# A change to a kernel

A Trainium2 kernel in raw Bass. Each change is traced through the code before it is run; then its result is given, and at the end why.

## The inputs

From the reference program:

~~~python
D_MODEL = 2048
BATCH = 1
SEQ = 1024
DEPTH = 1
DEC_BATCH = 8
DEC_SEQ = 16
PAST_LEN = 512
CHUNK = 64
Q_BLOCK = 128
EPS = 1e-6
D_CONV = D_MODEL // 2
CONV_WIDTH = 3
D_ATTN = D_MODEL - D_CONV
N_HEADS = 8
HEAD_DIM = D_ATTN // (2 * N_HEADS)
V_DIM = 2 * HEAD_DIM
D_PROJ = 3 * D_CONV + 3 * D_ATTN
SPLITS = (D_CONV, 2 * D_CONV, 3 * D_CONV, 3 * D_CONV + D_ATTN, 3 * D_CONV + 2 * D_ATTN)
N_GROUPS = 4
EXPERTS_PER_GROUP = 8
N_EXPERTS = N_GROUPS * EXPERTS_PER_GROUP
TOP_K = 2
D_EXPERT = 512
kernel_name = "hymba_conv_diffattn_hiermoe_stream_step"
_drawn_inputs = setup_inputs
def setup_inputs(seed: int = 0) -> dict:
    key = jax.random.key(seed)
    ks = jax.random.split(key, 24)
    nrm = lambda k, s, sc: jax.random.normal(k, s, jnp.float32) * sc
    L = DEPTH
    return {
        "x_prompt": nrm(ks[0], (BATCH, SEQ, D_MODEL), 1.0),
        "x_sample": nrm(ks[1], (DEC_BATCH, DEC_SEQ, D_MODEL), 1.0),
        "cache_k": nrm(ks[2], (L, DEC_BATCH, PAST_LEN, N_HEADS, 2, HEAD_DIM), 1.0),
        "cache_v": nrm(ks[3], (L, DEC_BATCH, PAST_LEN, N_HEADS, V_DIM), 1.0),
        "state_conv": nrm(ks[4], (L, DEC_BATCH, CONV_WIDTH - 1, D_CONV), 1.0),
        "norm_mix": 1.0 + nrm(ks[5], (L, D_MODEL), 0.02),
        "w_in": nrm(ks[6], (L, D_MODEL, D_PROJ), D_MODEL ** -0.5),
        "conv_w": nrm(ks[7], (L, CONV_WIDTH, D_CONV), CONV_WIDTH ** -0.5),
        "lambda_q1": nrm(ks[8], (L, HEAD_DIM), 0.1),
        "lambda_k1": nrm(ks[9], (L, HEAD_DIM), 0.1),
        "lambda_q2": nrm(ks[10], (L, HEAD_DIM), 0.1),
        "lambda_k2": nrm(ks[11], (L, HEAD_DIM), 0.1),
        "head_norm": 1.0 + nrm(ks[12], (L, V_DIM), 0.02),
        "w_out": nrm(ks[13], (L, D_MODEL, D_MODEL), D_MODEL ** -0.5),
        "norm_ffn": 1.0 + nrm(ks[14], (L, D_MODEL), 0.02),
        "w_router_group": nrm(ks[15], (L, D_MODEL, N_GROUPS), D_MODEL ** -0.5),
        "b_router_group": nrm(ks[16], (L, N_GROUPS), 0.01),
        "w_router_expert": nrm(ks[17], (L, D_MODEL, N_EXPERTS), D_MODEL ** -0.5),
        "b_router_expert": nrm(ks[18], (L, N_EXPERTS), 0.01),
        "w_expert_in": nrm(ks[19], (L, N_EXPERTS, D_MODEL, 2 * D_EXPERT), D_MODEL ** -0.5),
        "w_expert_out": nrm(ks[20], (L, N_EXPERTS, D_EXPERT, D_MODEL), D_EXPERT ** -0.5),
        "norm_final": 1.0 + nrm(ks[21], (D_MODEL,), 0.02),
    }
def setup_inputs(seed=0):
    import zlib
    import numpy as np
    out = dict(_drawn_inputs(seed))
    spreads = {}
    factors = {'lambda_k1': 6.625,
     'lambda_q2': 6.894,
     'head_norm': 9.5,
     'b_router_group': 15.372,
     'b_router_expert': 14.56,
     'norm_final': 7.59,
     'norm_ffn': 3.838}
    for name, (base, spread) in spreads.items():
        noise = np.random.default_rng([zlib.crc32(name.encode()), seed]).standard_normal(out[name].shape)
        drawn = base * np.exp(spread * noise) if base else spread * noise
        out[name] = __import__('jax').numpy.asarray(drawn.astype(out[name].dtype))
    for name, factor in factors.items():
        out[name] = (out[name] * factor).astype(out[name].dtype)
    return out
~~~

## The kernel

This version passes the check below. Parts that the changes do not touch are left out, as marked.

~~~python
from contextlib import ExitStack
import numpy as np
import concourse.bass as bass
from concourse import mybir
F32 = mybir.dt.float32
F32R = mybir.dt.float32r
I32 = mybir.dt.int32
U32 = mybir.dt.uint32
ALU = mybir.AluOpType
ACT = mybir.ActivationFunctionType
AX = mybir.AxisListType
ds = bass.ds
P = 128
D = 2048
# ... lines 15 to 18 left out
TOK = PROMPT + STREAMS * NEW
NT = TOK // P
KT = D // P
HALF = KT // 2
NB = 3
BLK = TOK // NB
DC = D // 2
CH = DC // P
HEADS = 8
# ... lines 28 to 33 left out
GROUPS = 4
PER = 8
EXPERTS = GROUPS * PER
TOPK = 2
DE = 512
NR = GROUPS + EXPERTS
GROUP = 2 * P
MAXG = TOPK * TOK // GROUP + EXPERTS - 1
SLOT_GROUPS = MAXG + 3
# ... lines 43 to 48 stand in the diff
        self.passed = nc.alloc_semaphore("passed")
    def sem(self, name):
        self.in_use.append(self.nc.alloc_semaphore(name))
        return self.in_use[-1]
    def clear_semaphores(self):
        self.nc.clear_and_free_semaphores(self.in_use)
        self.nc.all_engine_barrier()
        self.in_use = []
    def start_at_one(self, eng, *sems):
        for sem in sems:
            eng.sem_inc(sem, 1)
    def hold(self, eng):
# ... lines 61 to 66 stand in the diff
    with ExitStack() as mem:
        x = mem.enter_context(nc.sbuf_tensor("n_x", [P, SL, D], F32))
        g = mem.enter_context(nc.sbuf_tensor("n_g", [P, D], F32))
        ssq = mem.enter_context(nc.sbuf_tensor("n_ssq", [P, SL], F32))
        rstd = mem.enter_context(nc.sbuf_tensor("n_rstd", [P, SL], F32))
        small = mem.enter_context(nc.sbuf_tensor("n_small", [19, DC], F32))
        junk = mem.enter_context(nc.psum_tensor("n_junk", [P, D], F32))
        tp = mem.enter_context(nc.psum_tensor("n_tp", [P, 4, 512], F32))
        x_loaded = c.sems("n_x_loaded", SL)
        x_done = c.sems("n_x_done", SL)
        g_loaded, squared, ms_done = sem("n_g_loaded"), sem("n_squared"), sem("n_ms_done")
        small_loaded, small_turned, small_kept = sem("n_small_loaded"), sem("n_small_turned"), sem("n_small_kept")
        rstd_done, h_ready, turned = sem("n_rstd_done"), sem("n_h_ready"), sem("n_turned")
        hi_done, lo_done, ident0, ident_ready = sem("n_hi_done"), sem("n_lo_done"), sem("n_ident0"), sem("n_ident_ready")
# ... lines 81 to 84 left out
        with nc.Block() as block:
            @block.sync
            def _(sp):
                sp.dma_start(g[:], io.norm_mix.to_broadcast([P, D])).then_inc(g_loaded, 16)
                with sp.Fori(0, NT // SL) as i:
                    for s in range(SL):
                        sp.wait_ge(x_done[s], i + 1)
                        sp.dma_start(x[:, s, :], io.x[ds((i * SL + s) * P, P), :]).then_inc(x_loaded[s], 16)
# ... lines 93 to 96 left out
            def _(pool):
                pool.memset(c.ident[:], 0.0).then_inc(ident0, 1)
                pool.wait_ge(ident0, 1)
                pool.affine_select(out=c.ident[:], in_=c.ident[:], compare_op=ALU.not_equal, fill=1.0, base=0,
                                   pattern=[[-1, P]], channel_multiplier=1).then_inc(ident_ready, 1)
                pool.memset(c.eps[:], EPS).then_inc(ident_ready, 1)
            @block.scalar
            def _(act):
                def root(s, t):
                    act.activation(junk[:], x[:, s, :], ACT.Square, accum_out=ssq[:, s:s + 1]).then_inc(squared, 1)
                    act.wait_ge(squared, t + 1)
                    act.activation(ssq[:, s:s + 1], ssq[:, s:s + 1], ACT.Sqrt, bias=c.eps[:], scale=1.0 / D).then_inc(ms_done, 1)
                act.wait_ge(ident_ready, 2)
                act.wait_ge(x_loaded[0], 16)
                root(0, 0)
                def keep_hi(t, n):
                    for q in range(4):
                        act.wait_ge(turned, 4 * n + q + 1)
                        act.activation(hT_hi[:, 4 * q:4 * q + 4, ds(t * P, P)],
                                       tp[:, q, :].rearrange("p (a b) -> p a b", a=4), ACT.Copy).then_inc(hi_done, 1)
                with act.Fori(0, NT // SL - 1) as i:
                    for s in range(SL):
                        nx = (s + 1) % SL
                        act.wait_ge(x_loaded[nx], 16 * (i + 1 + (s == SL - 1)))
                        act.wait_ge(rstd_done, i * SL + s + 1)
                        root(nx, i * SL + s + 1)
                        keep_hi(i * SL + s, i * SL + s)
                for s in range(SL):
                    t = NT - SL + s
                    if s < SL - 1:
                        act.wait_ge(x_loaded[s + 1], 16 * (NT // SL))
                        act.wait_ge(rstd_done, t + 1)
                        root(s + 1, t + 1)
                    keep_hi(t, t)
                act.wait_ge(lam_step, 2)
                act.activation(lw[:, 2:4], lw[:, 0:2], ACT.Exp).then_inc(lam_exp, 1)
            @block.vector
            def _(dve):
                dve.wait_ge(g_loaded, 16)
                with dve.Fori(0, NT // SL) as i:
                    for s in range(SL):
                        t = i * SL + s
                        dve.wait_ge(ms_done, t + 1)
                        dve.reciprocal(rstd[:, s:s + 1], ssq[:, s:s + 1]).then_inc(rstd_done, 1)
                        dve.wait_ge(rstd_done, t + 1)
                        dve.scalar_tensor_tensor(x[:, s, :], x[:, s, :], rstd[:, s:s + 1], g[:], ALU.mult,
                                                 ALU.mult).then_inc(h_ready, 1)
                        for q in range(4):
                            dve.wait_ge(hi_done, 4 * t + q + 1)
                            dve.tensor_tensor(hT_lo[:, 4 * q:4 * q + 4, ds(t * P, P)],
                                              tp[:, q, :].rearrange("p (a b) -> p a b", a=4),
                                              hT_hi[:, 4 * q:4 * q + 4, ds(t * P, P)], ALU.subtract).then_inc(lo_done, 1)
                dve.wait_ge(small_turned, 1)
                dve.tensor_copy(c.taps[:], tp[:, 0, 0:CH * 19].rearrange("p (a b) -> p a b", a=CH)).then_inc(small_kept, 1)
                dve.wait_ge(lam_loaded, 32)
                lv = lamb[:].rearrange("p (m a) d -> p m a d", m=2)
                dve.tensor_tensor(lv[:, :, 0, :], lv[:, :, 0, :], lv[:, :, 1, :], ALU.mult).then_inc(lam_step, 1)
                dve.wait_ge(lam_step, 1)
                dve.tensor_reduce(lw[:, 0:2], lv[:, :, 0, :], AX.X, ALU.add).then_inc(lam_step, 1)
                dve.wait_ge(lam_exp, 1)
                dve.scalar_tensor_tensor(c.neglam[:], lw[:, 3:4], -LAM_INIT, lw[:, 2:3], ALU.add, ALU.subtract).then_inc(lam_step, 1)
                dve.tensor_scalar(c.hn[:], c.hn[:], 1.0 - LAM_INIT, None, ALU.mult).then_inc(lam_step, 1)
            @block.tensor
            def _(pe):
                c.start_at_one(pe, *x_done, lo_done)
                pe.wait_ge(ident_ready, 1)
                with pe.Fori(0, NT // SL) as i:
                    for s in range(SL):
                        t = i * SL + s
                        pe.wait_ge(h_ready, t + 1)
                        for q in range(4):
                            pe.wait_ge(lo_done, 4 * t + 1)
                            for j in range(4):
                                k = 4 * q + j
                                mm = pe.transpose(tp[:, q, j * P:(j + 1) * P], x[:, s, k * P:(k + 1) * P], c.ident[:])
                            mm.then_inc(turned, 1)
                        pe.wait_ge(turned, 4 * t + 4)
                        pe.sem_inc(x_done[s], 1)
                pe.wait_ge(small_loaded, 16)
                pe.wait_ge(lo_done, 4 * NT + 1)
# ... lines 177 to 179 left out
def weight_chunks(c, tag, w_raw, w_hi, w_lo):
    loaded, split = c.sems(f"{tag}_w_loaded", 2), c.sems(f"{tag}_w_split", 2)
    hi_done, half0_used = c.sem(f"{tag}_w_hi_done"), c.sem(f"{tag}_half0_used")
    z_done, z_kept = c.sems(f"{tag}_z_done", NB), c.sems(f"{tag}_z_kept", NB)
    def load(sp, n, w_cols):
        for half in range(2):
            sp.wait_ge(split[half], n + 1)
            c.hold(sp)
            sp.dma_start(w_raw[:, half * HALF:(half + 1) * HALF, :], w_cols(half)).then_inc(loaded[half], 16)
    def split_chunk(pool, n):
        for half in range(2):
# ... lines 191 to 194 left out
            pool.tensor_copy(w_hi[:, part, :], w_raw[:, part, :]).then_inc(hi_done, 1)
            pool.wait_ge(hi_done, 2 * n + half + 1)
            pool.tensor_tensor(w_lo[:, part, :], w_raw[:, part, :], w_hi[:, part, :], ALU.subtract).then_inc(split[half], 1)
# ... lines 198 to 215 left out
def phase_project(c, hT_hi, hT_lo):
    nc, io, sem = c.nc, c.io, c.sem
    NCONV = 3 * CH
    with ExitStack() as mem:
        def sb(name, shape, dt=F32):
            return mem.enter_context(nc.sbuf_tensor(name, shape, dt))
# ... lines 222 to 232 left out
        tp = mem.enter_context(nc.psum_tensor("p_tp", [P, NB, 512], F32))
        load, split_chunk, products, z_done, z_kept, first_counts = weight_chunks(c, "p", w_raw, w_hi, w_lo)
# ... lines 235 to 387 left out
def phase_attend(c, a_hi, a_lo, o_hi, o_lo):
    nc, io, sem = c.nc, c.io, c.sem
    QT = PROMPT // P
    with ExitStack() as mem:
        def sb(name, shape, dt=F32):
            return mem.enter_context(nc.sbuf_tensor(name, shape, dt))
# ... lines 394 to 402 left out
        ssq, rstd = sb("a_ssq", [P, QT]), sb("a_rstd", [P, QT])
# ... lines 404 to 411 left out
        turned, t_kept = c.sems("a_turned", 2), c.sems("a_t_kept", 2)
# ... lines 413 to 415 left out
        raw_loaded, split_hi, split_lo = sem("a_raw_loaded"), sem("a_split_hi"), sem("a_split_lo")
# ... lines 417 to 429 left out
        with nc.Block() as block:
# ... lines 431 to 584 left out
            def _(act):
# ... lines 586 to 599 left out
                def root(h):
                    act.wait_ge(sums_ready, h)
                    act.activation(ssq[:], ssq[:], ACT.Sqrt, bias=c.eps[:], scale=1.0 / VD).then_inc(root_ready, 1)
                def keep_out(h, turns=TURNS["out"]):
                    for n, at_turn in enumerate(turns):
                        bank, before = bank_use(h, at_turn)
# ... lines 606 to 628 left out
def phase_decode(c, o_hi, o_lo):
    nc, io, sem = c.nc, c.io, c.sem
# ... lines 631 to 633 left out
    with ExitStack() as mem:
        def sb(name, shape, dt=F32):
            return mem.enter_context(nc.sbuf_tensor(name, shape, dt))
# ... lines 637 to 647 left out
        ssq, rstd = sb("d_ssq", [P, HEADS]), sb("d_rstd", [P, HEADS])
# ... lines 649 to 798 left out
def phase_mix_out(c, a_hi, a_lo, o_hi, o_lo):
    nc, io, sem = c.nc, c.io, c.sem
    with ExitStack() as mem:
        def sb(name, shape, dt=F32):
            return mem.enter_context(nc.sbuf_tensor(name, shape, dt))
# ... lines 804 to 810 left out
        tp = mem.enter_context(nc.psum_tensor("m_tp", [P, NB, 512], F32))
        load, split_chunk, products, z_done, z_kept, first_counts = weight_chunks(c, "m", w_raw, w_hi, w_lo)
        e_ready, e_turned = sem("m_e_ready"), sem("m_e_turned")
        x_loaded, rows_ready, rows_stored = sem("m_x_loaded"), sem("m_rows_ready"), sem("m_rows_stored")
# ... lines 815 to 817 left out
        with nc.Block() as block:
# ... lines 819 to 845 left out
            def _(dve):
                def keep_e(n):
# ... lines 848 to 851 left out
                    dve.sem_inc(e_ready, 1)
                def add_rows(m):
                    dve.wait_ge(x_loaded, 16 * (m + 1))
                    dve.wait_ge(rows_stored, 16 * m + 1)
                    for b in range(NB):
                        dve.wait_ge(e_turned, NB * m + b + 1)
                        add = dve.tensor_tensor(rows[:, b * NB:(b + 1) * NB, :],
                                                tp[:, b, 0:NB * P].rearrange("p (a q) -> p a q", a=NB),
                                                x[:, b * NB:(b + 1) * NB, :], ALU.add)
                    add.then_inc(rows_ready, 1)
                keep_e(0)
                with dve.Fori(1, KT) as n:
                    add_rows(n - 1)
                    keep_e(n)
                add_rows(KT - 1)
            @block.scalar
            def _(act):
                with act.Fori(0, KT) as n:
                    act.wait_ge(rows_ready, n + 1)
                    act.dma_start(x[:], x_cols[:, :, ds(n * P, P)]).then_inc(x_loaded, 16)
# ... lines 872 to 880 stand in the diff
            return mem.enter_context(nc.sbuf_tensor(name, shape, dt))
        x = sb("r_x", [P, SL, D])
        g = sb("r_g", [P, D])
        xT = sb("r_xT", [P, KT, P])
        wr = sb("r_w", [P, KT, NR])
        br = sb("r_b", [P, NR])
        ssq, rstd = sb("r_ssq", [P, SL]), sb("r_rstd", [P, SL])
        junk = sb("r_junk", [P, D])
        lg = sb("r_lg", [P, NT, NR])
# ... lines 890 to 893 left out
        gm, gs, m1, m2, e1, e2, ex, wsum = (sb(f"r_{n}", [P, NT]) for n in ("gm", "gs", "m1", "m2", "e1", "e2", "ex", "wsum"))
        d4, x4, oh4 = (sb(f"r_{n}", [P, NT, GROUPS]) for n in ("d4", "x4", "oh4"))
        le, eq, oh1, oh2, both, carry, place = (sb(f"r_{n}", [P, NT, EXPERTS]) for n in ("le", "eq", "oh1", "oh2", "both", "carry", "place"))
        count, groups, end, start = (sb(f"r_{n}", [P, EXPERTS]) for n in ("count", "groups", "end", "start"))
        over = sb("r_over", [P, EXPERTS, NT])
        pos_f, pos = sb("r_pos_f", [P, NP]), sb("r_pos", [P, NP], U32)
        rows = sb("r_rows", [P, NP, 4], I32)
        empty = sb("r_empty", [P, 2 * SLOT_GROUPS, 4], I32)
        done_by, begun = (sb(f"r_{n}", [1, SLOT_GROUPS, EXPERTS]) for n in ("done_by", "begun"))
        first_slot, second_slots, group_f, paired = (sb(f"r_{n}", [1, SLOT_GROUPS]) for n in ("first_slot", "second_slots", "group_f", "paired"))
        slots_end = sb("r_slots_end", [1, EXPERTS])
        tp = mem.enter_context(nc.psum_tensor("r_tp", [P, 4, 512], F32))
        lg_ps = mem.enter_context(nc.psum_tensor("r_lg_ps", [P, 512], F32))
        cum_ps = mem.enter_context(nc.psum_tensor("r_cum", [P, 2, 512], F32))
        x_loaded, x_turned, h_stored = c.sems("r_x_loaded", SL), c.sems("r_x_turned", SL), c.sems("r_h_stored", SL)
        params, squared, root_done, rstd_done = sem("r_params"), sem("r_squared"), sem("r_root_done"), sem("r_rstd_done")
        h_ready, turned, kept_a, kept_v = sem("r_h_ready"), sem("r_turned"), sem("r_kept_a"), sem("r_kept_v")
# ... lines 911 to 917 stand in the diff
                sp.dma_start(g[:], io.norm_ffn.to_broadcast([P, D])).then_inc(params, 16)
                sp.dma_start(wr[:], io.w_router.rearrange("(k p) n -> p k n", p=P)).then_inc(params, 16)
                sp.dma_start(br[:], io.b_router.to_broadcast([P, NR])).then_inc(params, 16)
                with sp.Fori(0, NT // SL) as i:
                    for s in range(SL):
                        sp.wait_ge(x_turned[s], i + 1)
                        c.hold(sp)
# ... lines 925 to 930 stand in the diff
                pool.memset(ones[:], 1.0).then_inc(consts, 1)
                pool.memset(empty[:], 0).then_inc(consts, 1)
                pool.memset(rows[:], 0).then_inc(consts, 1)
                pool.iota(ints[:], pattern=[[1, 64]], base=0, channel_multiplier=0).then_inc(consts, 1)
# ... lines 935 to 943 left out
                pool.dma_start(io.slots.rearrange("(p t) f -> p (t f)", p=P), empty[:].rearrange("p t f -> p (t f)")).then_inc(emptied, 16)
                pool.wait_ge(emptied, 16)
                pool.wait_ge(slots_ready, 1)
                for n in range(NP):
                    pool.indirect_dma_start(out=io.slots, out_offset=bass.IndirectOffsetOnAxis(ap=pos[:, n:n + 1], axis=0),
                                            in_=rows[:, n, :], in_offset=None).then_inc(slots_stored, 16)
# ... lines 950 to 971 stand in the diff
                act.activation(ex[:], wsum[:], ACT.Exp).then_inc(exps_done, 1)
                for s in range(SL):
                    act.wait_ge(h_stored[s], 16 * (NT // SL) + 1)
            @block.tensor
            def _(pe):
                c.start_at_one(pe, *x_turned, *h_stored, rstd_done, logits_kept)
                pe.wait_ge(params, 48)
                with pe.Fori(0, NT // SL) as i:
                    for s in range(SL):
                        t = i * SL + s
                        pe.wait_ge(h_ready, t + 1)
                        for q in range(4):
# ... lines 984 to 986 left out
                            mm.then_inc(turned, 1)
                        pe.wait_ge(turned, 4 * t + 4)
                        pe.sem_inc(x_turned[s], 1)
                        pe.wait_ge(kept_a, 2 * t + 2)
                        pe.wait_ge(kept_v, 2 * t + 2)
                        pe.wait_ge(logits_kept, t + 1)
                        for k in range(KT):
                            mm = pe.matmul(lg_ps[:, 0:NR], xT[:, k, :], wr[:, k, :], start=(k == 0), stop=(k == KT - 1))
                        mm.then_inc(logits_done, 1)
                pe.wait_ge(chosen, 1)
                pe.wait_ge(consts, 7)
                n = NT * EXPERTS
                pe.matmul(cum_ps[:, 0, 0:n], tri[:], both[:].rearrange("p t e -> p (t e)"), start=True, stop=True)
                pe.matmul(cum_ps[:, 1, 0:n], ones[:], both[:].rearrange("p t e -> p (t e)"), start=True, stop=True).then_inc(summed, 1)
# ... lines 1001 to 1018 stand in the diff
                    ins.then_inc(step, 1)
                    dve.wait_ge(step, steps[0])
                def tt(out, a, b, op):
                    then(dve.tensor_tensor(out, a, b, op))
                def over_last(v, n):
                    return v.unsqueeze(2).to_broadcast([P, NT, n])
                def over_tiles(v, n):
                    return v.unsqueeze(1).to_broadcast([P, NT, n])
                dve.wait_ge(logits_kept, NT + 1)
# ... lines 1028 to 1039 left out
                dve.tensor_tensor(d4[:], lg[:, :, 0:GROUPS], over_last(gm[:], GROUPS), ALU.subtract).then_inc(gaps_ready, 1)
# ... lines 1041 to 1046 left out
                dve.tensor_tensor(wsum[:], m2[:], m1[:], ALU.subtract).then_inc(gaps_ready, 1)
                dve.tensor_tensor(both[:], oh1[:], oh2[:], ALU.add).then_inc(chosen, 1)
# ... lines 1049 to 1057 left out
                before = cum_ps[:, 0, 0:NT * EXPERTS].rearrange("p (t e) -> p t e", t=NT)
                total = cum_ps[:, 1, 0:NT * EXPERTS].rearrange("p (t e) -> p t e", t=NT)
                then(dve.memset(carry[:, 0, :], 0.0))
                for t in range(1, NT):
                    tt(carry[:, t, :], carry[:, t - 1, :], total[:, t - 1, :], ALU.add)
                tt(count[:], carry[:, NT - 1, :], total[:, NT - 1, :], ALU.add)
                tt(over[:], count[:].unsqueeze(2).to_broadcast([P, EXPERTS, NT]), thr[:].unsqueeze(1).to_broadcast([P, EXPERTS, NT]), ALU.is_gt)
                then(dve.tensor_reduce(groups[:], over[:], AX.X, ALU.add))
# ... lines 1066 to 1078 stand in the diff
                    return v.unsqueeze(1).to_broadcast([1, SLOT_GROUPS, EXPERTS])
                group_no = nums[0:1, 0:SLOT_GROUPS]
                tt(done_by[:], by_expert(end[0:1, :]), by_group(group_no), ALU.is_le)
# ... lines 1082 to 1087 stand in the diff
                tt(begun[:], by_expert(start[0:1, :]), by_group(first_slot[:]), ALU.is_le)
                tt(done_by[:], by_expert(slots_end[:]), by_group(second_slots[:]), ALU.is_gt)
                tt(begun[:], begun[:], done_by[:], ALU.mult)
                then(dve.tensor_reduce(paired[:], begun[:], AX.X, ALU.add))
# ... lines 1092 to 1108 stand in the diff
        xT_hi, xT_lo = sb("e_xT_hi", [P, 2, KT, P], F32R), sb("e_xT_lo", [P, 2, KT, P], F32R)
        sg, act_rows = sb("e_sg", [P, 2, DE]), sb("e_act", [P, 2, DE])
        aT_hi, aT_lo = sb("e_aT_hi", [P, 2, KE, P], F32R), sb("e_aT_lo", [P, 2, KE, P], F32R)
        y = sb("e_y", [P, 2, D])
# ... lines 1113 to 1123 stand in the diff
        a_turned, a_hi, a_kept = sem("e_a_turned"), sem("e_a_hi"), sem("e_a_kept")
# ... lines 1125 to 1132 stand in the diff
                with eng.If(g < count):
                    body(g)
            return count
        def pairs(eng, g):
            return eng.value_load(c.group_pairs[0:1, ds(g, 1)], min_val=0, max_val=MAXG)
        def by_size(eng, before, after, part):
            with eng.If(before < after):
                part(2)
            with eng.If(before == after):
                part(1)
        with nc.Block() as block:
            @block.sync
            def _(sp):
# ... lines 1146 to 1167 stand in the diff
            def _(pool):
                def gather_tile(r):
                    pool.indirect_dma_start(out=x[:, r, :], out_offset=None, in_=io.h2, in_offset=bass.IndirectOffsetOnAxis(
                        ap=gather_idx[:, r:r + 1].bitcast(U32), axis=0), bounds_check=TOK - 1, oob_is_err=False).then_inc(x_loaded, 16)
                def gather(g, before, after):
                    pool.wait_ge(idx_ready, g + 1)
                    c.hold(pool)
                    gather_tile(0)
                    with pool.If(before < after):
# ... lines 1177 to 1183 left out
                def body(g):
                    here, nx, nx2, nx3 = (pairs(pool, g + i) for i in range(4))
                    pool.wait_ge(x_turned, 4 * (g + nx2 + 2))
                    gather(g + 2, nx2, nx3)
                    def scatter(n):
                        for eng in range(2):
                            pool.wait_ge(y_kept[eng], 2 * (g + here + n) + 1)
# ... lines 1191 to 1196 left out
                    pool.wait_ge(y_stored, 16 * (g + nx + 1))
                    pool.sem_inc(y_free, 1)
                count = groups(pool, body)
# ... lines 1200 to 1203 left out
            def _(pe):
# ... lines 1205 to 1219 left out
                def body(g):
                    here, nx, nx2 = (pairs(pe, g + i) for i in range(3))
# ... lines 1222 to 1268 left out
            def unit_used(eng, g, u):
                eng.wait_ge(used[u % SPL], 3 * g + u // SPL + 2)
            def keep_y(eng, which, g, here, n, b, keep):
                for r in range(n):
                    m = b * n + r
                    if m % 2 == which:
                        if r == n - 1:
                            unit_used(eng, g, UIN + b)
                        else:
                            eng.wait_ge(first_done, 4 * here + b + 1)
                        keep(y[:, r, b * 512:(b + 1) * 512], y_ps[:, m % 2, :], wcol[:, r:r + 1]).then_inc(y_kept[which], 1)
# ... lines 1280 to 1284 left out
            def _(act):
                def split_hi(g, u):
                    r, s = u % RAW, u % SPL
                    act.wait_ge(raw_loaded[r], 32 * g + 16 * (u // RAW) + 16)
                    act.wait_ge(used[s], 3 * g + u // SPL + 1)
                    act.activation(w_hi[:, s, :], raw[:, r, :], ACT.Copy).then_inc(hi_done, 1)
                def keep_rows_hi(tile, r, quads):
                    for q in quads:
# ... lines 1293 to 1298 stand in the diff
                for u in range(AHEAD):
                    split_hi(0, u)
                def body(g):
                    here, nx, nx2 = (pairs(act, g + i) for i in range(3))
                    for u in range(AHEAD, UN - 1):
                        split_hi(g, u)
                    unit_used(act, g, UIN - 1)
                    c.hold(act)
                    def activate(n):
                        for r in range(n):
                            act.activation(sg[:, r, :], gu_ps[:, 2 * r, :], ACT.Silu).then_inc(silu_done, 1)
                        keep_rows_hi(g + here + n, 0, (0, 1))
                        for r in range(n):
                            act.wait_ge(a_turned, g + here + r + 1)
                            act.activation(aT_hi[:, r], bank(y_ps, r), ACT.Copy).then_inc(a_hi, 1)
# ... lines 1314 to 1321 left out
                    def keep(n):
                        for b in range(UOUT):
                            keep_y(act, 0, g, here, n, b, lambda out, ps, w: act.activation(out, ps, ACT.Copy, scale=w))
                            split_hi(g + 1, b)
# ... lines 1326 to 1328 left out
            def _(dve):
# ... lines 1330 to 1349 left out
                def body(g):
                    here, nx, nx2 = (pairs(dve, g + i) for i in range(3))
# ... lines 1352 to 1374 left out
                    def keep(n):
                        for b in range(UOUT):
                            keep_y(dve, 1, g, here, n, b, lambda out, ps, w: dve.tensor_scalar(out, ps, w, None, ALU.mult))
                            split_lo(g + 1, b)
                    by_size(dve, here, nx, keep)
                groups(dve, body)
def phase_final(c):
    nc, io, sem = c.nc, c.io, c.sem
    SL = 3
    with ExitStack() as mem:
        def sb(name, shape, dt=F32):
            return mem.enter_context(nc.sbuf_tensor(name, shape, dt))
        x, r0, r1 = (sb(f"f_{n}", [P, SL, D]) for n in ("x", "r0", "r1"))
        g, junk = sb("f_g", [P, D]), sb("f_junk", [P, D])
        ssq, rstd = sb("f_ssq", [P, SL]), sb("f_rstd", [P, SL])
        loaded, stored = c.sems("f_loaded", SL), c.sems("f_stored", SL)
        g_loaded, step, summed = sem("f_g_loaded"), sem("f_step"), sem("f_summed")
        squared, root_done, rstd_done, ready = sem("f_squared"), sem("f_root_done"), sem("f_rstd_done"), sem("f_ready")
        with nc.Block() as block:
# ... lines 1394 to 1404 left out
            def _(dve):
                def add(s, i, t):
# ... lines 1407 to 1410 left out
                def scale(s, t):
                    dve.wait_ge(root_done, t + 1)
                    dve.reciprocal(rstd[:, s:s + 1], ssq[:, s:s + 1]).then_inc(rstd_done, 1)
                    dve.wait_ge(rstd_done, t + 1)
                    dve.scalar_tensor_tensor(x[:, s, :], x[:, s, :], rstd[:, s:s + 1], g[:], ALU.mult, ALU.mult).then_inc(ready, 1)
# ... lines 1416 to 1445 left out
        self.norm_mix, self.w_in, self.lam, self.head_norm, self.w_out = norm_mix, w_in, lam, head_norm, w_out
        self.norm_ffn, self.w_router, self.b_router, self.w_ei, self.w_eo = norm_ffn, w_router, b_router, w_ei, w_eo
        self.norm_final, self.y_all, self.k_all, self.v_all, self.conv_all = norm_final, y_all, k_all, v_all, conv_all
def build(nc, io):
    io.chunks = nc.dram_tensor("chunks", (3 * CH, P, TOK), F32).ap()
    io.o_new = nc.dram_tensor("o_new", (STREAMS * NEW, DC), F32).ap()
    io.x1 = nc.dram_tensor("x1", (TOK, D), F32).ap()
    io.h2 = nc.dram_tensor("h2", (TOK, D), F32).ap()
    io.slots = nc.dram_tensor("slots", (SLOT_GROUPS * GROUP, 4), I32).ap()
    io.expert_rows = nc.dram_tensor("expert_rows", (TOPK * TOK, D), F32).ap()
    with ExitStack() as stack:
        c = Ctx(nc, io)
        def sb(name, shape, dt=F32):
            return stack.enter_context(nc.sbuf_tensor(name, shape, dt))
        c.ident = sb("ident", [P, P])
        c.eps = sb("eps", [P, 1])
# ... lines 1462 to 1464 left out
        c.group_expert = sb("group_expert", [1, SLOT_GROUPS], I32)
        c.group_count = sb("group_count", [1, 1], I32)
        c.group_pairs = sb("group_pairs", [1, SLOT_GROUPS], I32)
        with ExitStack() as mem:
            hT_hi = mem.enter_context(nc.sbuf_tensor("hT_hi", [P, KT, TOK], F32R))
            hT_lo = mem.enter_context(nc.sbuf_tensor("hT_lo", [P, KT, TOK], F32R))
            phase_norm(c, hT_hi, hT_lo)
            phase_project(c, hT_hi, hT_lo)
        with ExitStack() as mem:
            def cat(name):
                return mem.enter_context(nc.sbuf_tensor(name, [P, CH, TOK], F32R))
            o_hi, o_lo = cat("o_hi"), cat("o_lo")
            phase_decode(c, o_hi, o_lo)
            a_hi, a_lo = cat("a_hi"), cat("a_lo")
# ... lines 1479 to 1486 stand in the diff
           w_expert_in, w_expert_out, norm_final):
    import concourse.bacc as bacc
    from concourse.bass_utils import run_bass_kernel_spmd
    a = np.asarray
    arrays = dict(
        x=np.concatenate([a(x_prompt)[0], a(x_sample).reshape(STREAMS * NEW, D)]),
# ... lines 1493 to 1496 left out
        w_in=a(w_in)[0],
        lam=np.concatenate([a(v).reshape(1, DH) for v in (lambda_q1, lambda_k1, lambda_q2, lambda_k2)], axis=1),
        head_norm=a(head_norm).reshape(1, VD),
        w_out=a(w_out)[0],
# ... lines 1501 to 1503 left out
        w_ei=a(w_expert_in)[0],
        w_eo=a(w_expert_out)[0],
# ... lines 1506 to 1513 left out
    for name, shape in outs.items():
# ... lines 1515 to 1525 left out
~~~

## The check

Each version is built for the chip and then run in the instruction-level simulator with its race detector on. The run must end, and the outputs must be finite and agree with the reference within bounds. A version can fail by a data race, a semaphore race, a deadlock, NaN or inf, wrong values, a read of memory that it has not written, or a refusal by the build. The simulator fills memory that was never written with NaN and refuses most reads of bytes that still belong to an earlier tile. The race detector takes semaphore waits and drains, with what follows from them, as order. Queue order serves between TensorE's matmuls and transposes, except in the row-tile case below; on another engine it does not order a compute instruction's write after an earlier compute instruction's read, whatever the distance. It also counts as data races, when nothing orders them, two engines on one PSUM bank and 32-partition quadrant, reads included; two matmuls from different row tiles of one tiling mode into one bank and quadrant; and two Pool instructions in which different Q7 cores both read or both write the same 16 partitions, the cores being counted from each operand's start partition. A wait on an engine's compute instruction covers its earlier compute instructions. Most reads of SBUF or PSUM bytes last written under another tensor's name are refused, padding included.

## Change 1, to the kernel above

~~~diff
--- before.py
+++ after.py
@@ -43,6 +43,8 @@
 BIG = 1e30
 NO_ROW = 1 << 20
 U = 2 * D
+SL = 3
+RAW = 6
 class Ctx:
     def __init__(self, nc, io):
         self.nc, self.io, self.in_use = nc, io, []
@@ -61,6 +63,16 @@
         eng.sem_inc(self.passed, 1)
     def sems(self, name, n):
         return [self.sem(f"{name}{i}") for i in range(n)]
+def one_ahead(eng, front, back):
+    front(0, 0, 0)
+    with eng.Fori(0, NT // SL - 1) as i:
+        for s in range(SL):
+            front((s + 1) % SL, i + (s + 1) // SL, i * SL + s + 1)
+            back(s, i * SL + s)
+    for s in range(SL):
+        if s + 1 < SL:
+            front(s + 1, NT // SL - 1, NT - SL + s + 1)
+        back(s, NT - SL + s)
 def phase_norm(c, hT_hi, hT_lo):
     nc, io, sem = c.nc, c.io, c.sem
     SL = 3
@@ -872,9 +884,16 @@
                     act.wait_ge(rows_ready, n + 2)
                     act.dma_start(x1_cols[:, :, ds(n * P, P)], rows[:]).then_inc(rows_stored, 16)
                 act.wait_ge(rows_stored, 16 * KT + 1)
-def phase_route(c):
+UIN, UOUT = KT // 2, D // 512
+def load_unit(c, eng, raw, raw_loaded, expert, u):
+    r = u % RAW
+    if u < UIN:
+        w = c.io.w_ei.rearrange("e (u a p) n -> e u p a n", a=2, p=P)[ds(expert, 1), u, :, :, :].rearrange("e p a n -> (e p) a n")
+    else:
+        w = c.io.w_eo.rearrange("e (k p) (b n) -> e b p k n", p=P, n=512)[ds(expert, 1), u - UIN, :, :, :].rearrange("e p k n -> (e p) k n")
+    eng.dma_start(raw[:, r, :].rearrange("p (a n) -> p a n", a=w.shape[1]), w).then_inc(raw_loaded[r], 16)
+def phase_route(c, raw, raw_loaded):
     nc, io, sem = c.nc, c.io, c.sem
-    SL = 3
     NP = TOPK * NT
     with ExitStack() as mem:
         def sb(name, shape, dt=F32):
@@ -911,7 +930,7 @@
         logits_done, logits_kept = sem("r_logits_done"), sem("r_logits_kept")
         consts, step, gaps_ready, exps_done = sem("r_consts"), sem("r_step"), sem("r_gaps_ready"), sem("r_exps_done")
         chosen, summed = sem("r_chosen"), sem("r_summed")
-        emptied, slots_ready, slots_stored = sem("r_emptied"), sem("r_slots_ready"), sem("r_slots_stored")
+        plan_ready, emptied, slots_ready, slots_stored = sem("r_plan_ready"), sem("r_emptied"), sem("r_slots_ready"), sem("r_slots_stored")
         with nc.Block() as block:
             @block.sync
             def _(sp):
@@ -925,6 +944,10 @@
                         sp.wait_ge(h_stored[s], 16 * i + 1)
                         c.hold(sp)
                         sp.dma_start(x[:, s, :], io.x1[ds((i * SL + s) * P, P), :]).then_inc(x_loaded[s], 16)
+                sp.wait_ge(plan_ready, 1)
+                first = sp.value_load(c.group_expert[0:1, 0:1], min_val=0, max_val=EXPERTS - 1)
+                for u in range(RAW):
+                    load_unit(c, sp, raw, raw_loaded, first, u)
             @block.gpsimd
             def _(pool):
                 pool.memset(tri[:], 1.0).then_inc(consts, 1)
@@ -950,22 +973,20 @@
                 pool.wait_ge(slots_stored, 16 * NP)
             @block.scalar
             def _(act):
-                def root(s, t):
+                def root(s, i, t):
+                    act.wait_ge(x_loaded[s], 16 * (i + 1))
+                    act.wait_ge(rstd_done, t + 1)
                     act.activation(junk[:], x[:, s, :], ACT.Square, accum_out=ssq[:, s:s + 1]).then_inc(squared, 1)
                     act.wait_ge(squared, t + 1)
                     act.activation(ssq[:, s:s + 1], ssq[:, s:s + 1], ACT.Sqrt, bias=c.eps[:], scale=1.0 / D).then_inc(root_done, 1)
-                with act.Fori(0, NT // SL) as i:
-                    for s in range(SL):
-                        t = i * SL + s
-                        act.wait_ge(x_loaded[s], 16 * (i + 1))
-                        act.wait_ge(rstd_done, t + 1)
-                        root(s, t)
-                        act.wait_ge(h_ready, t + 1)
-                        act.dma_start(io.h2[ds(t * P, P), :], x[:, s, :]).then_inc(h_stored[s], 16)
-                        for q in (0, 2):
-                            act.wait_ge(turned, 4 * t + q + 1)
-                            act.activation(xT[:, 4 * q:4 * q + 4, :], tp[:, q, :].rearrange("p (a b) -> p a b", a=4),
-                                           ACT.Copy).then_inc(kept_a, 1)
+                def keep(s, t):
+                    act.wait_ge(h_ready, t + 1)
+                    act.dma_start(io.h2[ds(t * P, P), :], x[:, s, :]).then_inc(h_stored[s], 16)
+                    for q in (0, 2):
+                        act.wait_ge(turned, 4 * t + q + 1)
+                        act.activation(xT[:, 4 * q:4 * q + 4, :], tp[:, q, :].rearrange("p (a b) -> p a b", a=4),
+                                       ACT.Copy).then_inc(kept_a, 1)
+                one_ahead(act, root, keep)
                 act.wait_ge(gaps_ready, 1)
                 act.activation(x4[:], d4[:], ACT.Exp).then_inc(exps_done, 1)
                 act.wait_ge(gaps_ready, 2)
@@ -1001,18 +1022,18 @@
             @block.vector
             def _(dve):
                 dve.wait_ge(params, 48)
-                with dve.Fori(0, NT // SL) as i:
-                    for s in range(SL):
-                        t = i * SL + s
-                        dve.wait_ge(root_done, t + 1)
-                        dve.reciprocal(rstd[:, s:s + 1], ssq[:, s:s + 1]).then_inc(rstd_done, 1)
-                        dve.wait_ge(rstd_done, t + 2)
-                        dve.scalar_tensor_tensor(x[:, s, :], x[:, s, :], rstd[:, s:s + 1], g[:], ALU.mult, ALU.mult).then_inc(h_ready, 1)
-                        for q in (1, 3):
-                            dve.wait_ge(turned, 4 * t + q + 1)
-                            dve.tensor_copy(xT[:, 4 * q:4 * q + 4, :], tp[:, q, :].rearrange("p (a b) -> p a b", a=4)).then_inc(kept_v, 1)
-                        dve.wait_ge(logits_done, t + 1)
-                        dve.tensor_tensor(lg[:, ds(t, 1), :].rearrange("p a b -> p (a b)"), lg_ps[:, 0:NR], br[:], ALU.add).then_inc(logits_kept, 1)
+                def scale(s, i, t):
+                    dve.wait_ge(root_done, t + 1)
+                    dve.reciprocal(rstd[:, s:s + 1], ssq[:, s:s + 1]).then_inc(rstd_done, 1)
+                    dve.wait_ge(rstd_done, t + 2)
+                    dve.scalar_tensor_tensor(x[:, s, :], x[:, s, :], rstd[:, s:s + 1], g[:], ALU.mult, ALU.mult).then_inc(h_ready, 1)
+                def keep(s, t):
+                    for q in (1, 3):
+                        dve.wait_ge(turned, 4 * t + q + 1)
+                        dve.tensor_copy(xT[:, 4 * q:4 * q + 4, :], tp[:, q, :].rearrange("p (a b) -> p a b", a=4)).then_inc(kept_v, 1)
+                    dve.wait_ge(logits_done, t + 1)
+                    dve.tensor_tensor(lg[:, ds(t, 1), :].rearrange("p a b -> p (a b)"), lg_ps[:, 0:NR], br[:], ALU.add).then_inc(logits_kept, 1)
+                one_ahead(dve, scale, keep)
                 steps = [0]
                 def then(ins):
                     steps[0] += 1
@@ -1066,13 +1087,6 @@
                 then(dve.tensor_tensor_scan(end[:], ones[:, 0:EXPERTS], groups[:], 0.0, ALU.mult, ALU.add))
                 tt(start[:], end[:], groups[:], ALU.subtract)
                 then(dve.tensor_scalar(start[:], start[:], float(GROUP), None, ALU.mult))
-                tt(place[:], carry[:], before, ALU.add)
-                tt(place[:], place[:], over_tiles(start[:], EXPERTS), ALU.add)
-                tt(eq[:], place[:], oh1[:], ALU.mult)
-                then(dve.tensor_reduce(pos_f[:, 0:NT], eq[:], AX.X, ALU.add))
-                tt(eq[:], place[:], oh2[:], ALU.mult)
-                then(dve.tensor_reduce(pos_f[:, NT:NP], eq[:], AX.X, ALU.add))
-                dve.tensor_copy(pos[:], pos_f[:]).then_inc(slots_ready, 1)
                 def by_group(v):
                     return v.unsqueeze(2).to_broadcast([1, SLOT_GROUPS, EXPERTS])
                 def by_expert(v):
@@ -1082,6 +1096,14 @@
                 then(dve.tensor_reduce(group_f[:], done_by[:], AX.X, ALU.add))
                 then(dve.tensor_scalar(c.group_expert[:], group_f[:], EXPERTS - 1.0, None, ALU.min))
                 then(dve.tensor_copy(c.group_count[:], end[0:1, EXPERTS - 1:EXPERTS]))
+                dve.sem_inc(plan_ready, 1)
+                tt(place[:], carry[:], before, ALU.add)
+                tt(place[:], place[:], over_tiles(start[:], EXPERTS), ALU.add)
+                tt(eq[:], place[:], oh1[:], ALU.mult)
+                then(dve.tensor_reduce(pos_f[:, 0:NT], eq[:], AX.X, ALU.add))
+                tt(eq[:], place[:], oh2[:], ALU.mult)
+                then(dve.tensor_reduce(pos_f[:, NT:NP], eq[:], AX.X, ALU.add))
+                dve.tensor_copy(pos[:], pos_f[:]).then_inc(slots_ready, 1)
                 then(dve.tensor_scalar(first_slot[:], group_no, float(GROUP), None, ALU.mult))
                 then(dve.tensor_scalar(second_slots[:], first_slot[:], float(P), None, ALU.add))
                 tt(slots_end[:], start[0:1, :], count[0:1, :], ALU.add)
@@ -1092,17 +1114,15 @@
                 then(dve.tensor_tensor_scan(group_f[:], ones[0:1, 0:SLOT_GROUPS], paired[:], 0.0, ALU.mult, ALU.add))
                 tt(group_f[:], group_f[:], paired[:], ALU.subtract)
                 then(dve.tensor_copy(c.group_pairs[:], group_f[:]))
-def phase_experts(c):
+def phase_experts(c, raw, raw_loaded):
     nc, io, sem = c.nc, c.io, c.sem
-    UIN, UOUT = 8, 4
     UN = UIN + UOUT
     KE = DE // P
-    RAW, SPL = 6, 4
+    SPL = 4
     AHEAD = 4
     with ExitStack() as mem:
         def sb(name, shape, dt=F32):
             return mem.enter_context(nc.sbuf_tensor(name, shape, dt))
-        raw = sb("e_raw", [P, RAW, D])
         w_hi = sb("e_w_hi", [P, SPL, D], F32R)
         w_lo = sb("e_w_lo", [P, SPL, D], F32R)
         x = sb("e_x", [P, 2, D])
@@ -1113,11 +1133,12 @@
         table = sb("e_table", [P, 2 * SLOT_GROUPS, 4], I32)
         gather_idx, row_idx = sb("e_gather_idx", [P, 2], I32), sb("e_row_idx", [P, 2], I32)
         wcol = sb("e_wcol", [P, 2])
+        act_warm, warmed = sb("e_act_warm", [P, 1]), sem("e_warmed")
         gu_ps = mem.enter_context(nc.psum_tensor("e_gu", [P, 4, 512], F32))
         t_ps = mem.enter_context(nc.psum_tensor("e_t", [P, 2, 512], F32))
         y_ps = mem.enter_context(nc.psum_tensor("e_y_ps", [P, 2, 512], F32))
         table_loaded, x_cleared = sem("e_table_loaded"), sem("e_x_cleared")
-        raw_loaded, lo_done = c.sems("e_raw_loaded", RAW), c.sems("e_lo_done", RAW)
+        lo_done = c.sems("e_lo_done", RAW)
         hi_done, used = sem("e_hi_done"), c.sems("e_used", SPL)
         idx_ready, row_idx_ready = sem("e_idx_ready"), sem("e_row_idx_ready")
         x_loaded, x_turned, x_hi, x_kept = sem("e_x_loaded"), sem("e_x_turned"), sem("e_x_hi"), sem("e_x_kept")
@@ -1125,8 +1146,6 @@
         silu_done, act_ready = sem("e_silu_done"), sem("e_act_ready")
         first_done, y_kept, y_stored = sem("e_first_done"), c.sems("e_y_kept", 2), sem("e_y_stored")
         y_free = sem("e_y_free")
-        w_in = io.w_ei.rearrange("e (u a p) n -> e u p a n", a=2, p=P)
-        w_out = io.w_eo.rearrange("e (k p) (b n) -> e b p k n", p=P, n=512)
         def groups(eng, body):
             count = eng.value_load(c.group_count[0:1, 0:1], min_val=1, max_val=MAXG)
             with eng.Fori(0, MAXG) as g:
@@ -1146,22 +1165,14 @@
                 def load(g, ex, u):
                     r = u % RAW
                     sp.wait_ge(lo_done[r], 2 * g + u // RAW + 1)
-                    if u < UIN:
-                        sp.dma_start(raw[:, r, :].rearrange("p (a n) -> p a n", a=2),
-                                     w_in[ds(ex, 1), u, :, :, :].rearrange("e p a n -> (e p) a n")).then_inc(raw_loaded[r], 16)
-                    else:
-                        sp.dma_start(raw[:, r, :].rearrange("p (k n) -> p k n", k=KE),
-                                     w_out[ds(ex, 1), u - UIN, :, :, :].rearrange("e p k n -> (e p) k n")).then_inc(raw_loaded[r], 16)
+                    load_unit(c, sp, raw, raw_loaded, ex, u)
                 sp.dma_start(table[:], io.slots.rearrange("(t p) f -> p t f", p=P)).then_inc(table_loaded, 16)
-                ex0 = sp.value_load(c.group_expert[0:1, 0:1], min_val=0, max_val=EXPERTS - 1)
-                for u in range(AHEAD):
-                    load(0, ex0, u)
                 def body(g):
                     ex = sp.value_load(c.group_expert[0:1, ds(g, 1)], min_val=0, max_val=EXPERTS - 1)
-                    for u in range(AHEAD, UN):
+                    for u in range(RAW, UN):
                         load(g, ex, u)
                     nx = sp.value_load(c.group_expert[0:1, ds(g + 1, 1)], min_val=0, max_val=EXPERTS - 1)
-                    for u in range(AHEAD):
+                    for u in range(RAW):
                         load(g + 1, nx, u)
                 groups(sp, body)
             @block.gpsimd
@@ -1293,6 +1304,7 @@
                         act.wait_ge(x_turned, 4 * tile + q + 1)
                         act.activation(quad(xT_hi, r, q), bank(t_ps, q % 2), ACT.Copy).then_inc(x_hi, 1)
                 p1 = pairs(act, 1)
+                act.activation(act_warm[:], c.eps[:], ACT.Silu).then_inc(warmed, 1)
                 keep_rows_hi(0, 0, range(4))
                 with act.If(p1 > 0):
                     keep_rows_hi(1, 1, range(4))
@@ -1479,8 +1491,11 @@
             phase_attend(c, a_hi, a_lo, o_hi, o_lo)
             phase_mix_out(c, a_hi, a_lo, o_hi, o_lo)
         c.clear_semaphores()
-        phase_route(c)
-        phase_experts(c)
+        with ExitStack() as mem:
+            raw = mem.enter_context(nc.sbuf_tensor("expert_raw", [P, RAW, D], F32))
+            raw_loaded = c.sems("raw_loaded", RAW)
+            phase_route(c, raw, raw_loaded)
+            phase_experts(c, raw, raw_loaded)
         phase_final(c)
 def kernel(x_prompt, x_sample, cache_k, cache_v, state_conv, norm_mix, w_in, conv_w, lambda_q1, lambda_k1, lambda_q2,
            lambda_k2, head_norm, w_out, norm_ffn, w_router_group, b_router_group, w_router_expert, b_router_expert,
~~~

### Trace

1. The hunks in order.
 - Globals: `SL = 3` and `RAW = 6` are new module names.
 - `one_ahead(eng, front, back)` is new: a software pipeline over NT = 9 tiles.
 - `UIN, UOUT` become global (16//2 = 8, 2048//512 = 4). `load_unit` is new; it writes `raw[:, r, :]` and increments `raw_loaded[r]`.
 - `phase_route` takes `raw` and `raw_loaded` and has a new `plan_ready`. Its sync engine ends with six `load_unit` calls.
 - Route's scalar and vector loops go through `one_ahead`. They touch `x`, `ssq`, `rstd`, `junk`, `xT`, `tp`, `lg_ps` and their semaphores.
 - The `place`/`pos` arithmetic moves after `group_expert` and `group_count`, with `dve.sem_inc(plan_ready, 1)` between.
 - `phase_experts` drops its own `e_raw` and its first four loads. In `body` it loads `range(RAW, UN)`, then `range(RAW)` of the next group. It adds `act_warm` and `warmed`.
 - `build` opens a scope with `expert_raw` and `raw_loaded` around route and experts; `phase_final` follows outside that scope.

2. `one_ahead` trips. The opening call is `front(0, 0, 0)`. With i=0 the pairs are front(1,0,1)/back(0,0), front(2,0,2)/back(1,1), front(0,1,3)/back(2,2). With i=1 they end at front(0,2,6)/back(2,5). The tail gives front(1,2,7)/back(0,6), front(2,2,8)/back(1,7), back(2,8). All nine tiles appear once on each side.

3. Can the pipeline block? Scalar `root(1)` waits `rstd_done >= 2`, which is the start value 1 plus reciprocal 0. Vector `scale(0)` supplies it before anything else. Vector `scale(1)` waits `root_done >= 2`, and scalar issues that before `keep(0)`. For tile 3, `x_loaded[0] >= 32` needs the reload. That reload needs `x_turned[0] >= 2` (PE after tile 0) and `h_stored[0] >= 17`, from `keep(0, 0)`, issued two steps earlier. No cycle exists among the printed waits.

4. Are buffers in route overwritten too early? `junk` is rewritten by the next Square after `act.wait_ge(squared, t + 1)`. Column `ssq[:, s]` for t=3 was last read by reciprocal 0, and `rstd_done >= 4` means reciprocals 0 to 2 have completed. `rstd[:, 0]` written at t=3 must follow the read at t=0. Vector queue order does not give that, but the chain `h_ready` → PE → `x_turned[0]` → reload → `x_loaded[0]` → `root_done >= 4` does. `x[:, nx]` is scaled only after `root_done`. `xT` and `tp` are guarded by the `turned` and kept waits, and `lg_ps` by `logits_kept`, whose order is unchanged. Lines 984 to 986 are left out.

5. Is `plan_ready` honest? A bare `sem_inc` runs on the sequencer and does not mark an earlier instruction's completion. Here both preceding instructions go through `then`, which ends in `dve.wait_ge(step, steps[0])`. So `group_expert` has landed before the increment, and the sync engine's `value_load` follows its wait.

6. The moved arithmetic. `place` uses `carry`, `before` and `start`, all complete by then. `eq` is ordered by `then` between uses. `group_f` is converted to `group_expert` before it is reused for pairs. `pos` is written last and not touched later. Nothing is lost by the move.

7. Shapes in `load_unit`. For u < 8, `w` is [128, 2, 1024], and raw's 2048 columns split with a=2. For u >= 8 it is [128, 4, 512] with a=4. Both are legal.

8. Space. Route gains 48 KiB on roughly 77 KiB: three x tiles 24, g 8, xT 8, junk 8, the rest under 30. Experts trades `e_raw` for `expert_raw` of equal size and gains only a `[P, 1]` tile. Space is not the trouble. `act_warm` reads `c.eps`, which `phase_norm` wrote, and is never read.

9. Raw counts at the start of experts. Route leaves `raw_loaded[r] = 16` for r=0..5. `split_hi(0, 0)` waits 16, and u=6 waits 32. In `body(0)`, load u=6 waits `lo_done[0] >= 2`. The starting increments of `lo_done` are in lines left out; with a start of one this means unit 0 has been split. The six prologue writes into `raw` find the bytes free, since the barrier in `clear_semaphores` precedes and no earlier reader under this name exists. Values agree: 12 units per group give two loads per slot per group, 32 per group.

10. A middle trip. After group g, the sync engine loads u=0..5 of g+1, waiting `lo_done[r] >= 2g+3`, that is, units 6..11 of g split. In group g+1 `split_hi` consumes u=0..3 through `split_hi(g + 1, b)` in the preceding `keep`, and u=4.. through `for u in range(AHEAD, UN - 1)`. Each load is awaited by a consumer.

11. The last trip, g = count - 1. The body is not specialised for the last group, so loads for group `count` are still issued, now u=0..5 instead of 0..3. Who waits for them? Scalar's `keep` does `split_hi(g + 1, b)` for `b in range(UOUT)`, b=0..3, and so awaits `raw_loaded[0..3]` at 32·count + 16. Vector does `split_lo(g + 1, b)` for the same four. Units 4 and 5 of group `count` would be awaited only by `range(AHEAD, UN - 1)` in `body(count)`, which `eng.If(g < count)` skips. In the old code AHEAD = 4 loads met 4 splits exactly.

12. Could something else await slots 4 and 5? The sync block ends at `groups(sp, body)`, directly followed by `@block.gpsimd`, so the issuer does not. Vector ends with `groups(dve, body)`. Scalar's three hidden lines 1326 to 1328 have room for the `by_size` call, `groups`, and the vector decorator. Pool and PE tails are partly hidden, but the diff alters nothing there, and the old code had no outstanding load to await. A block's end ordering engine instructions does not make a DMA of the sync engine land: the Trainium skill on DMA says the completion semaphore at its full increment is the ordering an author has. The other phases printed here close with explicit waits such as `act.wait_ge(rows_stored, 16 * KT + 1)` and `pool.wait_ge(slots_stored, 16 * NP)`.

13. Who uses those bytes next? After the scope closes, `phase_final` allocates `f_x`, `f_r0` and `f_r1`, 24 KiB each per partition. `expert_raw` was the first tensor in its scope; slots 4 and 5 lie 32 to 48 KiB past its base. If the final phase starts from the same base, that is `f_r0[:, 1:3, :]`, at 24 to 48 KiB. Its buffers cover 72 KiB from there, so the overlap holds for any order of the three. Their filling lies in left-out lines, but they must be written. These writes and the two weight DMAs have no order: queue sharing gives none, since DMAs through one engine are not ordered in their writes.

14. Weighing. The route pipeline, the early plan and the raw counts hold on the printed lines. The surplus is certain on every schedule: two 1 MiB loads at the last group, into `raw[:, 4]` and `raw[:, 5]`, are awaited by nobody while their memory passes to `phase_final`. Values would probably survive in timing, since the loads are issued well before the end, yet no semaphore orders the two writers. The semaphores left with open increments come second, as a clear may follow in unseen lines. The forecast is a data race between the tail loads into `expert_raw` and the final phase's use of the same bytes.

Verdict before the run: it fails with a data race (chance of passing: 14 in 100).

### Result

The version failed with a data race.

~~~text
RaceCondition: Single-core race (core 0)
WRITE(f_r0) without proper synchronization with prior op WRITE(expert_raw) that updates raw_loaded4 to 1040, but this WRITE only waited on raw_loaded4 >= 1024 since its last clear or decrement (4 increments before that are not counted). Both are SDMA packets (numbered per (queue, engine) ring, over the whole run, in the order their producers registered them): prior is packets on HWDGE queue of SP (qSPDynamicHW) engines 0,1,2,3,4,5,6,7,8,9,10,11,12,13,14,15 (#600 on engine 0); current is packets on HWDGE queue of SP (qSPDynamicHW) engines 0,1,2,3,4,5,6,7,8,9,10,11,12,13,14,15 (#607 on engine 0) [cut]
Prior Instruction I-5483 :  SP DMACopy out=[dt.float32@expert_raw_set+8192:[[12288, 128], [1024, 2], [1, 1024]], R64[SP_bcreg0_lo:SP_bcreg0_hi]] in=[dt.float32@w_ei_set:R[SP_tmp_5481][[1024, 128], [131072, 2], [1, 1024]], R64[SP_bcreg0_lo:SP_bcreg0_hi]] queue=qSPDynamicHW mode=Copy oob_is_err=True cce_op=AluOpType.bypass single_packet=False ant_dge_precooked=True  update:S[raw_loaded4]+=16
Current Instruction I-7233 :  SP DMACopy out=[dt.float32@f_r0_set+2048:[[6144, 128], [1, 2048]], R64[SP_bcreg0_lo:SP_bcreg0_hi]] in=[dt.float32@expert_rows_set:R[SP_tmp_7230][[2048, 128], [1, 2048]], R64[SP_bcreg0_lo:SP_bcreg0_hi]] queue=qSPDynamicHW mode=Copy oob_is_err=True cce_op=AluOpType.bypass single_packet=False ant_dge_precooked=True  update:S[f_loaded1]+=16
~~~

## Trying a fix

Steps 11 to 13 found this: the prior write's `raw_loaded4` reaches 1040 = 32·32 + 16, unit 4 of unrun group 32; the current `f_r0` write has only 1024 behind it. Slot 5 shares the slip. The issuer's wait for both final counts keeps the six-unit prefetch.

~~~diff
--- before.py
+++ after.py
@@ -1175,5 +1175,7 @@
                     for u in range(RAW):
                         load(g + 1, nx, u)
-                groups(sp, body)
+                count = groups(sp, body)
+                for r in range(AHEAD, RAW):
+                    sp.wait_ge(raw_loaded[r], 32 * count + 16)
             @block.gpsimd
             def _(pool):
~~~

Slots 4 and 5 each receive one load in route, two per run group except one replaced by the next group's prefetch, so both end at 32·count + 16 and the new waits are exact and reachable. Slots 0 to 3 remain covered by `split_hi`. The value `count` must survive the loop on the sync engine, as `count = groups(pool, body)` suggests for Pool. A second, hidden fault in the final phase is the larger remaining risk; passing is likely. Chance of passing: 88 in 100.

The patched version passed the check.

The run confirms that awaiting the final counts of slots 4 and 5 closes the race; no run tested either wait alone, and the patched version was not run on a chip. It cures the fault and keeps the six-unit prefetch, surplus loads included. The forecast's "two per run group except one replaced by the next group's prefetch" is wrong: every run group issues two loads per slot, unit `r + 6` and the next group's unit `r`.

## Why change 1 failed

The deciding rule is that of the Trainium skill's DMA page: two DMAs on one queue are not ordered in their writes, and only the full semaphore increment shows that data has landed. Before the change, `range(AHEAD)` loaded only the four units that `split_hi(g + 1, b)` awaits. A chip is exposed too: late weight bytes could overwrite `f_r0` rows (not run).

The trace in hindsight. Step 11 decided it: six loads for group `count` against four splits. Step 13 then named the victim, slots 4 and 5 against `f_r0`, and the message confirms slot 4 against `f_r0` slot 1.

One slip is in step 13: "`f_r0[:, 1:3, :]`, at 24 to 48 KiB". The whole of `f_r0` spans 24 to 48 KiB; that slice spans 32 to 48.

Steps 12 and 13 leaned on left-out lines, the scalar tail and the filling of the final buffers. The result settles slot 4. Slot 5 is not named, though the same arithmetic applies to it. Step 14's second worry, the increments left open on those semaphores, is met in the patched version: the two loads are still issued, and the sync engine now awaits them.

To carry over. When a prefetch for the next loop trip is deepened, count its loads on the last trip against the waits that still run after it. A DMA load into SBUF that no wait or drain covers stays unordered with the next owner of those bytes.
